# A change to a kernel

A Trainium2 kernel in Tile for eight cores. Each change is traced through the code before it is run; then its result is given, and at the end why.

## The inputs

From the reference program:

~~~python
D_MODEL = 1024
BATCH = 1
SEQ = 512
DEPTH = 2
N_A_LAYERS = DEPTH // 2
N_B_LAYERS = DEPTH - N_A_LAYERS
GDN_HEADS = 8
GDN_DK = 128
GDN_DV = 128
D_QK = GDN_HEADS * GDN_DK
D_VA = GDN_HEADS * GDN_DV
GDN_CONV_CH = 2 * D_QK + D_VA
GDN_IN = 2 * D_QK + 2 * D_VA + 2 * GDN_HEADS
CONV_WIDTH = 4
CHUNK = 64
MLA_HEADS = 8
Q_LORA = 512
KV_LORA = 256
D_NOPE = 128
D_ROPE = 64
D_V = 128
ROPE_THETA = 10000.0
Q_BLOCK = 128
N_EXPERTS = 64
TOP_K = 8
N_GROUPS = 8
TOPK_GROUPS = 4
D_EXPERT = 256
D_SHARED = 256
ROUTED_SCALE = 2.5
EXPERT_BLOCK = 128
DN_ALPHA = (2 * DEPTH) ** 0.25
DN_BETA = (8 * DEPTH) ** -0.25
EPS = 1e-6
LN_EPS = 1e-5
F32 = jnp.float32
kernel_name = 'yoco_gdn_mla_moe_deepnorm'
~~~

The reference program's inputs, by name, type and shape, before any split over the cores:

~~~text
x: bfloat16 [1, 512, 1024]
a_w_in: bfloat16 [1, 1024, 4112]
a_conv_w: bfloat16 [1, 4, 3072]
a_A_log: bfloat16 [1, 8]
a_dt_bias: bfloat16 [1, 8]
a_onorm_w: bfloat16 [1, 128]
a_w_out: bfloat16 [1, 1024, 1024]
b_w_dq: bfloat16 [1, 1024, 512]
b_qnorm_w: bfloat16 [1, 512]
b_w_uq: bfloat16 [1, 512, 1536]
b_w_o: bfloat16 [1, 1024, 1024]
kv_w_dkv: bfloat16 [1024, 320]
kv_norm_w: bfloat16 [256]
kv_w_ukv: bfloat16 [256, 2048]
ln1_g: bfloat16 [2, 1024]
ln1_b: bfloat16 [2, 1024]
ln2_g: bfloat16 [2, 1024]
ln2_b: bfloat16 [2, 1024]
moe_w_router: bfloat16 [2, 1024, 64]
moe_router_bias: bfloat16 [2, 64]
moe_w_gate: bfloat16 [2, 64, 1024, 256]
moe_w_up: bfloat16 [2, 64, 1024, 256]
moe_w_down: bfloat16 [2, 64, 256, 1024]
moe_ws_gate: bfloat16 [2, 1024, 256]
moe_ws_up: bfloat16 [2, 1024, 256]
moe_ws_down: bfloat16 [2, 256, 1024]
~~~

## The kernel

This version passes the check below. Parts that the changes do not touch are left out, as marked.

~~~python
import ml_dtypes
import numpy as np
from concourse import mybir
import concourse.bass as bass
from concourse.kernels.custom_comms.mesh import (
    tile_mesh_allgather_device,
    tile_mesh_alltoall_device,
)
AXES = ("core_a", "core_b", "hbm")
GROUPS = [list(range(8))]
DT = mybir.dt
BF, F16, F32 = DT.bfloat16, DT.float16, DT.float32
Alu = mybir.AluOpType
AF = mybir.ActivationFunctionType
AX = mybir.AxisListType
ALPHA = 4.0 ** 0.25
EPS = 1e-6
LN_EPS = 1e-5
NEG = -1e30
NBUF = 6
CAP = 128
MAXP = 4
def input_shard_spec():
    return {
        "a_A_log": (None, AXES),
        "a_dt_bias": (None, AXES),
        "b_w_uq": (None, None, AXES),
        "kv_w_ukv": (None, AXES),
        "moe_w_gate": (None, AXES, None, None),
        "moe_w_up": (None, AXES, None, None),
        "moe_w_down": (None, AXES, None, None),
    }
def _mask_pack():
    p = np.arange(128)
    j, i = p[:, None], p[None, :]
    m_eq = np.where(i >= j, 0.0, NEG)
    m_el = np.where(i > j, 0.0, NEG)
    m_ca = np.concatenate([np.zeros((128, 384)), np.where(i <= j, 0.0, NEG)], 1)
    lv = []
    for l in range(7):
        b = 1 << l
        lv.append(-((j // (2 * b) == i // (2 * b)) & ((j // b) % 2 == 0) & ((i // b) % 2 == 1)).astype(np.float32))
    sel = [np.repeat((p % 8 == n)[:, None].astype(np.float32), 128, 1) for n in range(8)]
    return np.concatenate([m_eq, m_el, m_ca] + lv + sel, 1).astype(ml_dtypes.bfloat16)
def _parity_pack():
    p, r = np.arange(128)[:, None], np.arange(8)[None, :]
    return np.where(p // 64 == r % 2, 2.5, 0.0).astype(np.float32)
def _rope_pack():
    inv = 1.0 / (10000.0 ** (np.arange(0, 64, 2, dtype=np.float32) / 64))
    ang = (np.arange(512, dtype=np.float32)[:, None] * inv[None, :]).astype(np.float32)
    cos, sin = np.cos(ang).T, np.sin(ang).T
    return np.concatenate([cos, cos, -sin, sin], 0).astype(np.float32)
def kernel(tc, ins, outs):
    nc = tc.nc
    V, S, G, T, D = nc.vector, nc.scalar, nc.gpsimd, nc.tensor, nc.sync
    pid_d = nc.sync.partition_id()
    pid_v = nc.vector.partition_id()
    pid_g = nc.gpsimd.partition_id()
    def bc(ap, shape):
        return ap.to_broadcast(shape)
    def wview(t):
        return t.rearrange("(k p) c -> p k c", p=128)
    with tc.sbuf_pool(name="main", bufs=1) as pool, tc.psum_pool(name="ps", bufs=4) as psum:
        uid = [0]
        SYNC = mybir.DependencyInfo(mybir.DependencyClass.Sync, mybir.DependencyReason.DATA)
        def load(out, in_, after=None, **kw):
            i = D.dma_start(out=out, in_=in_, **kw)
            if after is not None:
                tc.add_manual_dep(i.ins, after.ins.name, SYNC, reason="keep bulk loads off the exchanges")
            return i
        def sb(shape, dt, name):
            return pool.tile(shape, dt, name=name)
        one_tag = [False]
        def ps(shape=(128, 512), dt=F32, tag=None):
            uid[0] += 1
            tag = tag or ("ps" if one_tag[0] else ("ps", "pp", "pq", "pp")[uid[0] % 4])
            return psum.tile(list(shape), dt, name="ps%d" % uid[0], tag=tag, bufs=4 if tag == "pp" else 2)
        S.preload_act_table_set("natural_log_exp_and_others")
        x_tok = pool.tile([128, 4, 1024], BF, name="x_tok", tag="xa")
# ... lines 80 to 83 left out
        wq = pool.tile([128, 8, 4, 128], BF, name="w_in_qkvz", tag="yr")
        def load_w(n):
            D.dma_start(out=wq[:, :, n, :], in_=w_in[:, :, bass.ds(pid_d * 128 + n * 1024, 128)])
# ... lines 87 to 111 left out
        w_out = pool.tile([128, 8, 1024], BF, name="w_out", tag="wo")
        D.dma_start(out=w_out[:], in_=wview(ins["a_w_out"][0]))
        lnrow = sb([70, 128], BF, "lnrow")
        for n, nm in enumerate(["ln1_g", "ln1_b", "ln2_g", "ln2_b"]):
# ... lines 116 to 119 left out
        def load_shared(l, after=None):
            o = moe_w[l]
            o["router"] = pool.tile([128, 8, 64], BF, name="w_router%d" % l, tag="router")
            load(o["router"][:], wview(ins["moe_w_router"][l]), after)
            o["rbias"] = pool.tile([128, 64], BF, name="rbias%d" % l)
            load(o["rbias"][:], ins["moe_router_bias"][l:l + 1, :].to_broadcast([128, 64]), after)
            o["sg"] = pool.tile([128, 8, 256], BF, name="sg%d" % l, tag="sg")
            o["su"] = pool.tile([128, 8, 256], BF, name="su%d" % l, tag="su")
            o["sd"] = pool.tile([128, 2, 1024], BF, name="sd%d" % l, tag="sd")
            load(o["sg"][:], wview(ins["moe_ws_gate"][l]), after)
            load(o["su"][:], wview(ins["moe_ws_up"][l]), after)
            load(o["sd"][:], wview(ins["moe_ws_down"][l]), after)
        def load_gu(l, e, after=None):
            gu = pool.tile([128, 8, 512], BF, name="gu%d_%d" % (e, l), tag="wgu", bufs=NBUF)
            load(gu[:, :, 0:256], wview(ins["moe_w_gate"][l, e]), after)
            load(gu[:, :, 256:512], wview(ins["moe_w_up"][l, e]), after)
            moe_w[l]["gu", e] = gu
        def load_wd(l, e, after=None):
            wd = pool.tile([128, 2, 1024], BF, name="wd%d_%d" % (e, l), tag="wd", bufs=NBUF)
            load(wd[:], wview(ins["moe_w_down"][l, e]), after)
            moe_w[l]["d", e] = wd
        def load_experts(l, es, after=None):
            for e in es:
                load_gu(l, e, after)
                load_wd(l, e, after)
# ... lines 145 to 154 left out
        id_bf = sb([128, 128], BF, "id_bf")
        V.tensor_scalar(id_bf[:], dif[:], 0.0, None, op0=Alu.is_equal)
        id_h = sb([128, 128], F16, "id_h")
# ... lines 158 to 174 left out
        one_h = sb([128, 128], F16, "one_h")
# ... lines 176 to 188 left out
        xds = [nc.dram_tensor("xdram%d" % l, [640, 1024], F16) for l in range(2)]
        yds = [[nc.dram_tensor("ydram%d%s" % (l, t), [640, 1024], F16) for t in "ab"] for l in range(2)]
# ... lines 191 to 198 left out
        def zero_fill(l, after=None):
            load(xds[l][0:128, :], zer[:], after)
            for t in range(2):
                for a in range(5):
                    load(yds[l][t][a * 128:(a + 1) * 128, :], zer[:], after)
        stage = [tc.sbuf_pool(name="gdn", bufs=1)]
        cur = [stage[0].__enter__()]
        def sb(shape, dt, name):
            return cur[0].tile(shape, dt, name=name)
        def next_stage(nm):
            stage[0].__exit__(None, None, None)
            stage[0] = tc.sbuf_pool(name=nm, bufs=1)
            cur[0] = stage[0].__enter__()
# ... lines 212 to 220 left out
        hT = pool.tile([128, 8, 64], F32, name="hT_x", tag="h", bufs=2)
        V.tensor_copy(hT[:], xT[:, :, bass.ds(pid_v * 64, 64)])
        def proj_mm(n, p, ks):
            for k in ks:
                T.matmul(p[:], lhsT=wq[:, k, n, :], rhs=xT[:, k, :], start=(k == 0), stop=(k == 7))
        def conv_in(n, p):
            for w in range(4):
                V.tensor_scalar(diag[:, n, w, :], id_bf[:], cwf[:, n, w:w + 1], None, op0=Alu.mult)
            pr = cur[0].tile([128, 516], F16, name="proj%d" % n, tag="proj", bufs=2)
            G.memset(pr[:, 0:3], 0.0)
            V.tensor_copy(pr[:, 3:515], p[:])
            return pr
        def conv(n, pr, tag=None):
            p2 = ps(tag=tag)
            for w in range(4):
                T.matmul(p2[:], lhsT=diag[:, n, w, :], rhs=pr[:, w:w + 512], start=(w == 0), stop=(w == 3))
            return p2
        def act_silu(n, p2):
            o = sb([128, 512], F16, "qkv%d" % n)
            S.activation(o[:], p2[:], AF.Silu)
            return o
# ... lines 242 to 288 left out
        sqk = cur[0].tile([128, 512], BF, name="sqk", tag="sq")
# ... lines 290 to 296 left out
        CLR, CKD, CGL, CB = 0, 1, 2, 3
# ... lines 298 to 320 left out
        rn = cur[0].tile([128, 2, 512], F32, name="rn")
# ... lines 322 to 326 left out
        EL = sb([128, 512], F16, "EL")
        EQ = sb([128, 512], F16, "EQ")
        RQ = sb([128, 512], F16, "RQ")
# ... lines 330 to 338 left out
        LT = sb([128, 4, 128], F16, "LT")
        V.tensor_tensor(LT[:].rearrange("p a b -> p (a b)"), pKK[:], EL[:], op=Alu.mult)
        for c in range(4):
            cs = slice(c * 128, (c + 1) * 128)
            S.activation(EQ[:, cs], pEQ[:, cs], AF.Exp, bias=ng[:, c:c + 1])
        S.activation(RQ[:], pRQ[:], AF.Exp)
# ... lines 345 to 347 left out
        ltall = pool.tile([128, 7, 4, 128], F16, name="ltall", tag="xa")
        lts = []
        def level_mask(l, eng):
            t = ltall[:, l]
            eng.tensor_tensor(t, LT[:], bc(lvm[:, l:l + 1, :], [128, 4, 128]), op=Alu.mult)
            lts.append(t)
        level_mask(0, V)
        level_mask(1, V)
        for l in range(2, 7):
            level_mask(l, G)
        one_tag[0] = True
        halves = (slice(0, 2), slice(2, 4))
        pA = [ps([128, 2, 128], tag="pp") for _ in halves]
        pT_ = [ps([128, 2, 128], tag="pp") for _ in halves]
        A, Tm = [None, None], [None, None]
        def snap(dst, src, l, q, nm, eng):
            t = cur[0].tile([128, 2, 128], F16, name="%s_%d_%d" % (nm, l, q), tag="%s%d" % (nm, q), bufs=2)
            (S.copy if eng is S else eng.tensor_copy)(t[:], src[:])
            dst[q] = t
        for q, h_ in enumerate(halves):
            id2 = bc(id_h[:].unsqueeze(1), [128, 2, 128])
            T.matmul(pT_[q][:], lhsT=id_h[:], rhs=id2, start=True, stop=False)
            T.matmul(pA[q][:], lhsT=id_h[:], rhs=id2, start=True, stop=False)
            for i in range(2):
                T.matmul(pT_[q][:, i, :], lhsT=lts[0][:, q * 2 + i, :], rhs=id_h[:], start=False, stop=(i == 1))
            T.matmul(pA[q][:], lhsT=id_h[:], rhs=lts[0][:, h_, :], start=False, stop=True)
            snap(Tm, pT_[q], 0, q, "Tm", S)
            snap(A, pA[q], 0, q, "Am", V)
        def fill(l):
            if l == 3:
                held["vc"] = conv(2, pr2, tag="pq")
            elif l == 1:
                for c in range(4):
                    cs = slice(c * 128, (c + 1) * 128)
                    T.transpose(hold("k", [128, 4, 128], F16)[:, c, :], kn[:, cs], id_h[:])
            elif l in (2, 4):
                for c in range(l - 2, l):
                    for k in range(8):
                        T.matmul(hold("z", [128, 4, 128])[:, c, :], lhsT=xT[:, k, c * 128:(c + 1) * 128], rhs=wq[:, k, 3, :],
                                 start=(k == 0), stop=(k == 7))
                if l == 4:
                    T.matmul(hold("nq")[:], lhsT=one_bf[:], rhs=sqq[:], start=True, stop=True)
            elif l == 5:
                for c in range(4):
                    cs = slice(c * 128, (c + 1) * 128)
                    T.transpose(hold("v", [128, 4, 128], F16)[:, c, :], vT[0][:, cs], id_h[:])
        def side_work(l):
            if l == 1:
                S.preload_act_table_set("silu_and_others")
                qT.append(act_silu(0, pqc))
                V.tensor_tensor(kw[:], hold("k")[:], eb(CLR), op=Alu.mult)
            elif l == 2:
                V.tensor_tensor(kd[:], hold("k")[:], eb(CKD), op=Alu.mult)
                V.tensor_tensor(sqq[:], qT[0][:], qT[0][:], op=Alu.mult)
            elif l == 3:
                vT.append(act_silu(2, held["vc"]))
            elif l == 4:
                S.activation(zs[:], hold("z")[:], AF.Silu)
                S.preload_act_table_set("natural_log_exp_and_others")
                S.activation(rn[:, 1, :], hold("nq")[:], AF.Ln, bias=epsc[:, 0:1])
                S.activation(rn16[:, 1, :], rn[:, 1, :], AF.Exp, scale=-0.5, bias=epsc[:, 3:4])
                G.tensor_tensor(zs[:], zs[:], bc(onorm[:].unsqueeze(1), [128, 4, 128]), op=Alu.mult)
            elif l == 5:
                V.tensor_tensor(qn_[:], qT[0][:], rn16[:, 1, :], op=Alu.mult)
                G.tensor_tensor(qg[:], qn_[:], RQ[:], op=Alu.mult)
                V.tensor_tensor(vb[:], hold("v")[:], eb(CB), op=Alu.mult)
            elif l == 6:
                for c in range(4):
                    cs = slice(c * 128, (c + 1) * 128)
                    T.matmul(hold("kq")[:, cs], lhsT=kn[:, cs], rhs=qn_[:, cs], start=True, stop=True)
                V.tensor_tensor(attnT[:], hold("kq")[:], EQ[:], op=Alu.mult)
        sqq = cur[0].tile([128, 512], BF, name="sqq", tag="sq")
# ... lines 420 to 422 left out
        def hold(nm, shape=(128, 512), dt=F32):
            if nm not in held:
                held[nm] = ps(shape, dt, tag="pq")
            return held[nm]
        qn_ = sb([128, 512], F16, "qn_")
        qg = sb([128, 512], F16, "qg")
        kw = pool.tile([128, 4, 128], F16, name="kw", tag="hhi", bufs=2)
        kd = pool.tile([128, 4, 128], F16, name="kd", tag="hhi", bufs=2)
        vb = pool.tile([128, 4, 128], F16, name="vb", tag="hlo", bufs=2)
        attnT = pool.tile([128, 512], F16, name="attnT", tag="hlo", bufs=2)
        eb = lambda n: bc(ecol[:, n, :].unsqueeze(2), [128, 4, 128])
        for l in range(1, 7):
            M1 = [None, None]
            for q in range(2):
                pm = ps([128, 2, 128], tag="ps")
                for i in range(2):
                    T.matmul(pm[:, i, :], lhsT=lts[l][:, q * 2 + i, :], rhs=Tm[q][:, i, :], start=True, stop=True)
                snap(M1, pm, l, q, "M1", S if q and l not in (2, 5) else V)
            fill(l)
            for q in range(2):
# ... lines 443 to 449 left out
                if l < 6:
                    snap(Tm, pT_[q], l, q, "Tm", S if l not in (1, 5) else V)
                snap(A, pA[q], l, q, "Am", V if (q == 0 or l < 6) else S)
            side_work(l)
        one_tag[0] = False
        plr = ps([128, 70], BF)
        T.transpose(plr[:], lnrow[:], id_bf[0:70, 0:70])
        lnpq = pool.tile([128, 70], F32, name="lnpq")
        V.tensor_copy(lnpq[:], plr[:])
# ... lines 459 to 466 left out
        wT = sb([128, 4, 128], F16, "wT")
        S.copy(wT[:], pw[:])
        u = rn[:, 0, :].rearrange("p (a b) -> p a b", a=4)
        vn0 = cur[0].tile([128, 128], F16, name="vn0", tag="vn", bufs=2)
        V.tensor_copy(vn0[:], pu[:, 0, :])
        V.tensor_copy(u[:, 1:4, :], pu[:, 1:4, :])
        ogT = pool.tile([128, 512], F16, name="ogT", tag="oT")
# ... lines 474 to 478 left out
        def put_og(c):
            pT = ps([128, 128], F16)
            T.transpose(pT[:], og[:, c, :], id_h[:])
            S.copy(ogT[:, c * 128:(c + 1) * 128], pT[:])
        for c in range(4):
            cs = slice(c * 128, (c + 1) * 128)
            vn = vn0 if c == 0 else cur[0].tile([128, 128], F16, name="vn%d" % c, tag="vn", bufs=2)
            if c > 0:
# ... lines 487 to 496 left out
            if c < 3:
                S16n = cur[0].tile([128, 128], F16, name="S16_%d" % c, tag="S16_", bufs=2)
                S32n = cur[0].tile([128, 128], F32, name="S32_%d" % c, tag="S32_", bufs=2)
                if c == 0:
                    V.tensor_copy(S16n[:], pS[:])
                    V.tensor_copy(S32n[:], pS[:])
                else:
                    V.scalar_tensor_tensor(S16n[:], S32[:], ecol[:, CGL, c:c + 1], pS[:], op0=Alu.mult, op1=Alu.add)
                    V.scalar_tensor_tensor(S32n[:], S32[:], ecol[:, CGL, c:c + 1], pS[:], op0=Alu.mult, op1=Alu.add)
                S16, S32 = S16n, S32n
            S.activation(sq_j[:], po[:], AF.Square, accum_out=ssq[:, c:c + 1])
            S.activation(rstd[:, c:c + 1], ssq[:, c:c + 1], AF.Ln, scale=1.0 / 128, bias=epsc[:, 0:1])
            S.activation(rstd[:, c:c + 1], rstd[:, c:c + 1], AF.Exp, scale=-0.5)
            V.scalar_tensor_tensor(og[:, c, :], po[:], rstd[:, c:c + 1], zs[:, c, :], op0=Alu.mult, op1=Alu.mult)
            if c > 0:
                put_og(c - 1)
        put_og(3)
        def exchange_heads(oT, nm):
            rec = pool.tile([128, 8, 64], F16, name="rec_" + nm, tag="rec")
            tile_mesh_alltoall_device(tc, rec[:], oT[:].rearrange("p (s t) -> p s t", s=8), "R p S t -> S p R t",
                                      replica_groups=GROUPS)
            return rec
        def out_proj(rec, w):
            p = ps([128, 8, 64])
            got = None
            for d in range(8):
                for h in range(8):
                    i_ = T.matmul(p[:, d, :], lhsT=w[:, h, d * 128:(d + 1) * 128], rhs=rec[:, h, :],
                                  start=(h == 0), stop=(h == 7))
                    got = got or i_
            return p, got
        def layer_norm(h_prev, p, which, l, nm):
            y32 = sb([128, 8, 64], F32, "y32" + nm)
            y16 = pool.tile([128, 8, 64], F16, name="y16" + nm, tag="oT")
            ysq = sb([128, 8, 64], BF, "ysq" + nm)
            st = ps([128, 2, 64])
            for q in range(2):
                hs = slice(q * 4, q * 4 + 4)
                V.scalar_tensor_tensor(y32[:, hs, :], h_prev[:, hs, :], ALPHA, p[:, hs, :], op0=Alu.mult, op1=Alu.add)
                V.tensor_copy(y16[:, hs, :], y32[:, hs, :])
                S.activation(ysq[:, hs, :], y32[:, hs, :], AF.Square)
# ... lines 538 to 549 left out
            S.activation(rs[:], var[:], AF.Ln, bias=epsc[:, 1:2])
            S.activation(rs[:], rs[:], AF.Exp, scale=-0.5)
            h = pool.tile([128, 8, 64], F32, name="h" + nm, tag="h", bufs=2)
            hi = pool.tile([128, 8, 64], F16, name="hhi" + nm, tag="hhi", bufs=2)
            lo = pool.tile([128, 8, 64], F16, name="hlo" + nm, tag="hlo", bufs=2)
            for q in range(2):
                hs = slice(q * 4, q * 4 + 4)
                V.tensor_tensor(y32[:, hs, :], y32[:, hs, :], bc(rs[:].unsqueeze(1), [128, 4, 64]), op=Alu.mult)
                for d in range(q * 4, q * 4 + 4):
                    g_, b_ = lnp[:, 2 * which, l, d:d + 1], lnp[:, 2 * which + 1, l, d:d + 1]
                    if d % 2 == 0:
                        S.activation(h[:, d, :], y32[:, d, :], AF.Identity, scale=g_, bias=b_)
                    else:
                        V.tensor_scalar(h[:, d, :], y32[:, d, :], g_, b_, op0=Alu.mult, op1=Alu.add)
                V.tensor_copy(hi[:, hs, :], h[:, hs, :])
                V.tensor_tensor(lo[:, hs, :], h[:, hs, :], hi[:, hs, :], op=Alu.subtract)
            return h, hi, lo
        def moe(l, h, hi, lo):
            W = moe_w[l]
            nm = "m%d" % l
            got_x = []
            pxs = ps([64, 8, 128], F16)
            for d in range(8):
                T.transpose(pxs[:, d, :], hi[:, d, :], id_h[:])
            xs = sb([64, 1024], F16, "xs" + nm)
            V.tensor_copy(xs[:, 0:512], pxs[:, 0:4, :].rearrange("p a b -> p (a b)"))
            S.copy(xs[:, 512:1024], pxs[:, 4:8, :].rearrange("p a b -> p (a b)"))
            xdram, ydram = xds[l], yds[l]
            tile_mesh_allgather_device(tc, xdram[128:640, :], xs[:], "R p f -> S (R p) f", replica_groups=GROUPS)
            pl = ps([128, 64])
            for half in range(2):
                n = 0
                for src in (hi, lo):
                    for d in range(8):
                        T.matmul(pl[half * 64:half * 64 + 64, :], lhsT=src[:, d, :], rhs=W["router"][:, d, :],
                                 start=(n == 0), stop=(n == 15), tile_position=(0, half * 64))
                        n += 1
            sc = sb([128, 64], F32, "sc" + nm)
            S.activation(sc[:], pl[:], AF.Exp, scale=-1.0)
            S.preload_act_table_set("silu_and_others")
            V.tensor_scalar(sc[:], sc[:], 1.0, None, op0=Alu.add)
            V.reciprocal(sc[:], sc[:])
            bi = sb([128, 64], F32, "bi" + nm)
            V.tensor_tensor(bi[:], sc[:], W["rbias"][:], op=Alu.add)
            m8 = sb([128, 8, 8], F32, "m8" + nm)
            for g in range(8):
                V.max(m8[:, g, :], bi[:, g * 8:(g + 1) * 8])
            gs = sb([128, 8], F32, "gs" + nm)
            V.tensor_tensor(gs[:], m8[:, :, 0], m8[:, :, 1], op=Alu.add)
            gm = sb([128, 8], F32, "gm" + nm)
            V.max(gm[:], gs[:])
            gk = sb([128, 8], F32, "gk" + nm)
            V.tensor_scalar(gk[:], gs[:], gm[:, 3:4], 1.0, op0=Alu.is_ge, op1=Alu.subtract)
            mb = sb([128, 8, 8], F32, "mb" + nm)
            V.scalar_tensor_tensor(mb[:], bc(gk[:].unsqueeze(2), [128, 8, 8]), 1e30, bi[:].rearrange("p (g e) -> p g e", g=8),
                                   op0=Alu.mult, op1=Alu.add)
            t8 = sb([128, 8], F32, "t8" + nm)
            V.max(t8[:], mb[:].rearrange("p g e -> p (g e)"))
            wt = sb([128, 64], F32, "wt" + nm)
            ws = sb([128, 1], F32, "ws" + nm)
            V.scalar_tensor_tensor(wt[:], mb[:].rearrange("p g e -> p (g e)"), t8[:, 7:8], sc[:], op0=Alu.is_ge, op1=Alu.mult,
                                   accum_out=ws[:])
            V.tensor_scalar(ws[:], ws[:], 1e-20, None, op0=Alu.add)
            V.reciprocal(ws[:], ws[:])
            gate = sb([128, 64], F16, "gate" + nm)
            V.tensor_scalar(gate[:], wt[:], ws[:, 0:1], parc[:, 0:1], op0=Alu.mult, op1=Alu.mult)
            grec = sb([128, 8, 8], F16, "grec" + nm)
            tile_mesh_alltoall_device(tc, grec[:], gate[:].rearrange("p (s e) -> p s e", s=8), "R p S e -> S p R e",
                                      replica_groups=GROUPS)
            pgu = ps([128, 4, 64])
            for m in range(4):
                w = W["sg"] if m < 2 else W["su"]
                for d in range(8):
                    T.matmul(pgu[:, m, :], lhsT=w[:, d, (m % 2) * 128:(m % 2 + 1) * 128], rhs=hi[:, d, :],
                             start=(d == 0), stop=(d == 7))
            sgl = sb([128, 2, 64], F32, "sgl" + nm)
            S.activation(sgl[:], pgu[:, 0:2, :], AF.Silu)
            hs = sb([128, 2, 64], F16, "hs" + nm)
            V.tensor_tensor(hs[:], sgl[:], pgu[:, 2:4, :], op=Alu.mult)
            psh = ps([128, 8, 64])
            for d in range(8):
                for m in range(2):
                    T.matmul(psh[:, d, :], lhsT=W["sd"][:, m, d * 128:(d + 1) * 128], rhs=hs[:, m, :],
                             start=(m == 0), stop=(m == 1))
            res = sb([128, 8, 64], F32, "res" + nm)
            V.scalar_tensor_tensor(res[:], psh[:], 1.0 / ALPHA, h[:], op0=Alu.mult, op1=Alu.add)
            tg = sb([128, 4, 8, 2], F16, "tg" + nm)
            G.tensor_copy(tg[:, :, :, 0], bc(tokid[:].unsqueeze(2), [128, 4, 8]))
            g4 = grec[:].rearrange("p (c two) e -> p c two e", two=2)
            got_g = V.tensor_tensor(tg[:, :, :, 1], g4[:, :, 0, :], g4[:, :, 1, :], op=Alu.add)
            load_gu(l, 5, got_g)
            sel = sb([128, 4, 8], F16, "sel" + nm)
            V.tensor_scalar(sel[:], tg[:, :, :, 1], 0.0, None, op0=Alu.is_gt)
            ppos = ps([128, 4, 8])
            T.matmul(ppos[:], lhsT=tri_h[:], rhs=sel[:], start=True, stop=False)
            for c in range(3):
                T.matmul(ppos[:, c + 1:4, :], lhsT=one_h[:], rhs=bc(sel[:, c:c + 1, :], [128, 3 - c, 8]),
                         start=False, stop=(c == 2))
            posm = sb([128, 4, 8], F32, "posm" + nm)
            V.scalar_tensor_tensor(posm[:], ppos[:], 1.0, sel[:], op0=Alu.add, op1=Alu.mult)
            idx = sb([128, 8], DT.int32, "idx" + nm)
            wsl = sb([128, 8], F32, "wsl" + nm)
            pix = ps([128, 8, 2])
            def gather(pm, e_pm, e, px, ix, ws_, tgc, suffix):
                P = cur[0].tile([128, 4, 128], F16, name="P%s%s" % (suffix, nm), tag="P", bufs=2)
                for c in range(4):
                    V.tensor_scalar(P[:, c, :], iota1[:], pm[:, c, e_pm], None, op0=Alu.is_equal)
                for c in range(4):
                    T.matmul(px, lhsT=P[:, c, :], rhs=tgc(c), start=(c == 0), stop=(c == 3))
                V.tensor_scalar(ix, px[:, 0:1], prow[:, 0:1], None, op0=Alu.max)
                V.tensor_copy(ws_, px[:, 1:2])
                xg = cur[0].tile([128, 1024], F16, name="xg%s%s" % (suffix, nm), tag="xg", bufs=7)
                G.indirect_dma_start(out=xg[:], out_offset=None, in_=xdram[:, :],
                                     in_offset=bass.IndirectOffsetOnAxis(ap=ix, axis=0))
                return xg
            def st_in(xg, suffix):
                pxt = ps([128, 8, 128], F16)
                for d in range(8):
                    got_x.append(T.transpose(pxt[:, d, :], xg[:, d * 128:(d + 1) * 128], id_h[:]))
                xt = cur[0].tile([128, 8, 128], F16, name="xt%s%s" % (suffix, nm), tag="xt", bufs=2)
                V.tensor_copy(xt[:, 0:4, :], pxt[:, 0:4, :])
                S.copy(xt[:, 4:8, :], pxt[:, 4:8, :])
                return xt
            def st_gu(xt, gu, ws_, suffix):
                p = ps()
                for d in range(8):
                    T.matmul(p[:], lhsT=xt[:, d, :], rhs=gu[:, d, :], start=(d == 0), stop=(d == 7))
                sl = cur[0].tile([128, 256], F32, name="sl%s%s" % (suffix, nm), tag="sl", bufs=2)
                S.activation(sl[:], p[:, 0:256], AF.Silu)
                hu = cur[0].tile([128, 256], F16, name="hu%s%s" % (suffix, nm), tag="hu", bufs=2)
                V.scalar_tensor_tensor(hu[:], sl[:], ws_, p[:, 256:512], op0=Alu.mult, op1=Alu.mult)
                return hu
            def st_t(hu, suffix):
                p = ps([128, 2, 128], F16)
                for m in range(2):
                    T.transpose(p[:, m, :], hu[:, m * 128:(m + 1) * 128], id_h[:])
                ht = cur[0].tile([128, 2, 128], F16, name="ht%s%s" % (suffix, nm), tag="ht", bufs=2)
                V.tensor_copy(ht[:], p[:])
                return ht
            def st_dn(ht, wd, ix, suffix, table=1):
                Y = cur[0].tile([128, 1024], F16, name="Y%s%s" % (suffix, nm), tag="Y", bufs=4)
                for hh in range(2):
                    p = ps()
                    for m in range(2):
                        T.matmul(p[:], lhsT=ht[:, m, :], rhs=wd[:, m, hh * 512:(hh + 1) * 512],
                                 start=(m == 0), stop=(m == 1))
                    (S.copy if hh else V.tensor_copy)(Y[:, hh * 512:(hh + 1) * 512], p[:])
                G.indirect_dma_start(out=ydram[table][:, :], out_offset=bass.IndirectOffsetOnAxis(ap=ix, axis=0),
                                     in_=Y[:], in_offset=None, compute_op=Alu.add)
            Xg = [gather(posm, slice(e, e + 1), e, pix[:, e, :], idx[:, e:e + 1], wsl[:, e:e + 1],
                         lambda c, e=e: tg[:, c, e, :], "%d" % e) for e in range(8)]
            yrec = pool.tile([128, 8, 1024], F16, name="yrec" + nm, tag="xa")
            def send(table):
                tile_mesh_alltoall_device(tc, yrec[table * 64:table * 64 + 64], ydram[table][128:640, :],
                                          "R (S p) f -> S p R f", replica_groups=GROUPS)
            xt = {0: st_in(Xg[0], "0")}
            load_wd(l, 5, got_x[0])
            hu, ht = {}, {}
            for e in range(9):
                if e < 8:
                    hu[e] = st_gu(xt[e], W["gu", e], wsl[:, e:e + 1], "%d" % e)
                if e > 0:
                    ht[e - 1] = st_t(hu[e - 1], "%d" % (e - 1))
                if e + 1 < 8:
                    xt[e + 1] = st_in(Xg[e + 1], "%d" % (e + 1))
                    if e in (1, 2):
                        load_experts(l, [e + 5], got_x[-1])
                    elif e == 4 and l == 0:
                        load_latent(got_x[-1])
                    elif e == 5 and l == 0:
                        load_experts(1, range(1), got_x[-1])
                if e > 0:
                    st_dn(ht[e - 1], W["d", e - 1], idx[:, e - 1:e], "%d" % (e - 1), 0 if e - 1 in (0, 2, 4) else 1)
                if e == 7:
                    send(0)
            pcnt = ps([128, 8])
            for c in range(4):
                T.matmul(pcnt[0:1, :], lhsT=one_h[:, 0:1], rhs=sel[:, c, :], start=(c == 0), stop=(c == 3))
            npass = sb([1, 9], F32, "npass" + nm)
            V.tensor_scalar(npass[:, 0:8], pcnt[0:1, :], float(CAP), None, op0=Alu.is_gt)
            for k in range(2, MAXP):
                V.scalar_tensor_tensor(npass[:, 0:8], pcnt[0:1, :], float(CAP * k), npass[:, 0:8],
                                       op0=Alu.is_gt, op1=Alu.add)
            V.reduce_max(npass[:, 8:9], npass[:, 0:8], axis=AX.X)
            npi = sb([1, 9], DT.int32, "npi" + nm)
            V.tensor_copy(npi[:], npass[:])
            most = nc.values_load(npi[0:1, 8:9], min_val=0, max_val=MAXP - 1)
            with tc.If(most > 0):
                for e in range(8):
                    n_e = nc.values_load(npi[0:1, e:e + 1], min_val=0, max_val=MAXP - 1)
                    with tc.For_i(0, n_e, 1):
                        V.tensor_scalar(posm[:, :, e], posm[:, :, e], -float(CAP), None, op0=Alu.add)
                        sfx = "f%d" % e
                        W["gu", e] = pool.tile([128, 8, 512], BF, name="gu%s_%d" % (sfx, l), tag="yr")
                        load(W["gu", e][:, :, 0:256], wview(ins["moe_w_gate"][l, e]))
                        load(W["gu", e][:, :, 256:512], wview(ins["moe_w_up"][l, e]))
                        W["d", e] = pool.tile([128, 2, 1024], BF, name="wd%s_%d" % (sfx, l), tag="rec2")
                        load(W["d", e][:], wview(ins["moe_w_down"][l, e]))
                        pixf = ps([128, 2])
                        idxf = cur[0].tile([128, 1], DT.int32, name="idx%s%s" % (sfx, nm), tag="idxf")
                        wsf = cur[0].tile([128, 1], F32, name="wsl%s%s" % (sfx, nm), tag="wslf")
                        xg = gather(posm, slice(e, e + 1), e, pixf[:], idxf[:], wsf[:],
                                    lambda c, e=e: tg[:, c, e, :], sfx)
                        st_dn(st_t(st_gu(st_in(xg, sfx), W["gu", e], wsf[:], sfx), sfx), W["d", e], idxf[:], sfx)
            S.preload_act_table_set("natural_log_exp_and_others")
            send(1)
            pr = ps([128, 8, 64])
            first = []
            for d in range(8):
                for r in range(8):
                    first.append(T.matmul(pr[:, d, :], lhsT=yrec[:, r, d * 128:(d + 1) * 128], rhs=id2h[:],
                             start=(r == 0), stop=(r == 7)))
            return res, pr, first[0]
        lat_w = []
        def load_latent(after):
            w_dqkv = pool.tile([128, 8, 832], BF, name="w_dqkv", tag="wo")
            load(w_dqkv[:, :, 0:512], wview(ins["b_w_dq"][0]), after)
            load(w_dqkv[:, :, 512:832], wview(ins["kv_w_dkv"]), after)
            lat_w.append(w_dqkv)
        def ln_after_moe(l, h, hi, lo, nm):
            res, pr, first = moe(l, h, hi, lo)
            return layer_norm(res, pr, 1, l, nm) + (first,)
        rec0 = exchange_heads(ogT, "a")
        next_stage("moe0")
        p0, got_a = out_proj(rec0, w_out)
        zero_fill(0, got_a)
        load_wd(0, 3, got_a)
        load_experts(0, range(4, 5), got_a)
        h1, h1h, h1l = layer_norm(hT, p0, 0, 0, "a")
        h2, h2h, h2l, got_y = ln_after_moe(0, h1, h1h, h1l, "b")
        load_shared(1, got_y)
        load_experts(1, range(1, 2), got_y)
        next_stage("mla")
        man.__exit__(None, None, None)
        man = tc.manual_schedule(engines={mybir.EngineType.Activation, mybir.EngineType.PE})
        man.__enter__()
        w_dq, w_dkv = lat_w[0][:, :, 0:512], lat_w[0][:, :, 512:832]
        lat = [sb([128, 7, 64], F16, "lat%d" % i) for i in range(2)]
        pc = ps([128, 6, 64])
        pkr = ps([64, 2, 64])
        for m in range(6):
            for si, src in enumerate((h2h, h2l)):
                for d in range(8):
                    lw = w_dq[:, d, m * 128:(m + 1) * 128] if m < 4 else w_dkv[:, d, (m - 4) * 128:(m - 3) * 128]
                    T.matmul(pc[:, m, :], lhsT=lw, rhs=src[:, d, :], start=(si == 0 and d == 0), stop=(si == 1 and d == 7))
        for sw in range(2):
            for half in range(2):
                sh = half ^ sw
                for si, src in enumerate((h2h, h2l)):
                    for d in range(8):
                        T.matmul(pkr[half * 32:(half + 1) * 32, sw, :], lhsT=w_dkv[:, d, 256 + sh * 32:256 + sh * 32 + 32],
                                 rhs=src[:, d, :], start=(si == 0 and d == 0), stop=(si == 1 and d == 7),
                                 tile_position=(0, half * 32))
        rloc = sb([128, 64], F32, "rloc")
        G.tensor_copy(rloc[:], rope[:, bass.ds(pid_g * 64, 64)])
        rsin = sb([64, 64], F32, "rsin")
        G.tensor_copy(rsin[:], rloc[64:128, :])
# ... lines 807 to 819 left out
        lrs = sb([128, 2, 64], F32, "lrs")
        S.activation(lrs[:, 0, :], pst[:, 0, :], AF.Ln, scale=1.0 / 512, bias=epsc[:, 0:1])
        S.activation(lrs[:, 1, :], pst[:, 1, :], AF.Ln, scale=1.0 / 256, bias=epsc[:, 0:1])
        S.activation(lrs[:], lrs[:], AF.Exp, scale=-0.5)
        kr1 = sb([64, 2, 64], F32, "kr1")
        V.tensor_tensor(kr1[:, 0, :], pkr[:, 0, :], rloc[0:64, :], op=Alu.mult)
        V.tensor_tensor(kr1[:, 1, :], pkr[:, 1, :], rsin[:], op=Alu.mult)
        kr2 = sb([64, 64], F32, "kr2")
        G.tensor_tensor(kr2[:], kr1[:, 0, :], kr1[:, 1, :], op=Alu.add)
        krl = sb([64, 64], F16, "krl")
        G.tensor_copy(lat[0][0:64, 6, :], kr2[:])
# ... lines 831 to 835 left out
        V.tensor_tensor(lc[:, 4:6, :], lc[:, 4:6, :], bc(lrs[:, 1:2, :], [128, 2, 64]), op=Alu.mult)
        S.copy(lat[0][:, 0:6, :], lc[:])
        lall = [pool.tile([128, 8, 7, 64], F16, name="lall%d" % i, tag=("xa", "yr")[i]) for i in range(2)]
        tile_mesh_allgather_device(tc, lall[0][:], lat[0][:], "R p k t -> S p R k t", replica_groups=GROUPS)
# ... lines 840 to 860 left out
        w_o = pool.tile([128, 8, 1024], BF, name="w_o", tag="wo")
        load(w_o[:], wview(ins["b_w_o"][0]), got_lat)
        load_experts(1, range(2, 3), got_lat)
        qh = [[sb([128, 512], F16, "qh%d%d" % (a, b)) for b in range(2)] for a in range(2)]
        kh = [sb([128, 512], F16, "kh%d" % b) for b in range(2)]
        vtk = sb([128, 4, 128], F16, "vtk")
        S.copy(vtk[:], pvv[:])
        S.copy(kh[0][:], pkn[:])
        V.tensor_tensor(kh[1][:], pkn[:], kh[0][:], op=Alu.subtract)
        S.copy(qh[0][0][:], pq[:])
        V.tensor_tensor(qh[0][1][:], pq[:], qh[0][0][:], op=Alu.subtract)
        qr32 = sb([128, 512], F32, "qr32")
        V.tensor_tensor(qr32[:], pqr[:], rope[:], op=Alu.mult)
        S.copy(qh[1][0][:], qr32[:])
        V.tensor_tensor(qh[1][1][:], qr32[:], qh[1][0][:], op=Alu.subtract)
        khr = lambda part, b, nk: kh[b][:, 0:nk] if part == 0 else lall[b][:, 0:nk // 64, 6, :]
        oT = pool.tile([128, 512], F16, name="oT", tag="oT")
        SCALE = 192.0 ** -0.5
# ... lines 879 to 882 left out
        for i in blocks:
            T.matmul(sc_ps[i][:, 0:(i + 1) * 128], lhsT=id_bf[:], rhs=caus[:, (3 - i) * 128:512], start=True, stop=False)
        for part in range(2):
            for i in blocks:
                nk = (i + 1) * 128
                qs = slice(i * 128, (i + 1) * 128)
                for n, (a, b) in enumerate(((0, 0), (0, 1), (1, 0))):
                    T.matmul(sc_ps[i][:, 0:nk], lhsT=qh[part][a][:, qs], rhs=khr(part, b, nk), start=False,
                             stop=(part == 1 and n == 2))
        def soft_a(i):
            nk = (i + 1) * 128
            p = sc_ps[i]
            mx = sb([128, 2], F32, "mx%d" % i)
            V.reduce_max(mx[:, 0:1], p[:, 0:nk], axis=AX.X)
            V.tensor_scalar(mx[:, 1:2], mx[:, 0:1], -SCALE, None, op0=Alu.mult)
            pe = cur[0].tile([128, 512], F32, name="pe%d" % i, tag="pe", bufs=2)
            sm = sb([128, 2], F32, "sm%d" % i)
            S.activation(pe[:, 0:nk], p[:, 0:nk], AF.Exp, scale=SCALE, bias=mx[:, 1:2], accum_out=sm[:, 0:1])
            V.reciprocal(sm[:, 1:2], sm[:, 0:1])
            pn = cur[0].tile([128, 512], F16, name="pn%d" % i, tag="pn", bufs=2)
            V.tensor_scalar(pn[:, 0:nk], pe[:, 0:nk], sm[:, 1:2], None, op0=Alu.mult)
            pns[i] = pn
        def soft_b(i):
            pt = ps([128, 4, 128], F16)
            for c in range(i + 1):
                T.transpose(pt[:, c, :], pns[i][:, c * 128:(c + 1) * 128], id_h[:])
            pTs = cur[0].tile([128, 4, 128], F16, name="pTs%d" % i, tag="pTs", bufs=2)
            S.copy(pTs[:, 0:i + 1, :], pt[:, 0:i + 1, :])
            pns[i] = pTs
        def soft_c(i):
            po = ps([128, 128])
            for c in range(i + 1):
                T.matmul(po[:], lhsT=vtk[:, c, :], rhs=pns[i][:, c, :], start=(c == 0), stop=(c == i))
            V.tensor_copy(oT[:, i * 128:(i + 1) * 128], po[:])
# ... lines 917 to 927 left out
        soft_c(0)
        man.__exit__(None, None, None)
        man = tc.manual_schedule(engines={mybir.EngineType.Activation})
        man.__enter__()
        rec1 = exchange_heads(oT, "b")
        next_stage("moe1")
        p1, got_o = out_proj(rec1, w_o)
        load_experts(1, range(3, 5), got_o)
        h3, h3h, h3l = layer_norm(h2, p1, 0, 1, "c")
        h4, _, _, _ = ln_after_moe(1, h3, h3h, h3l, "d")
        of = pool.tile([64, 1024], BF, name="of", tag="h", bufs=2)
        for hh in range(2):
            p = ps([64, 4, 128])
            for d in range(4):
                T.transpose(p[:, d, :], h4[:, hh * 4 + d, :], idf)
            (V.tensor_copy if hh else S.copy)(of[:, hh * 512:(hh + 1) * 512], p[:].rearrange("p a b -> p (a b)"))
        oall = pool.tile([64, 8, 1024], BF, name="oall", tag="xa")
        tile_mesh_allgather_device(tc, oall[:], of[:], "R p f -> S p R f", replica_groups=GROUPS)
        for hh in range(2):
            (D if hh else S).dma_start(out=outs[0][0].rearrange("(r p) f -> p r f", p=64)[:, hh * 4:hh * 4 + 4, :],
                                       in_=oall[:, hh * 4:hh * 4 + 4, :])
        man.__exit__(None, None, None)
        stage[0].__exit__(None, None, None)
~~~

## The check

Each version is built for the chip and then run in the instruction-level simulator with its race detector on. The run must end, and the outputs must be finite and agree with the reference within bounds. A version can fail by a data race, a semaphore race, a deadlock, NaN or inf, wrong values, a read of memory that it has not written, or a refusal by the build. The simulator fills memory that was never written with NaN and refuses most reads of bytes that still belong to an earlier tile. Tile gives a tile its slot at its first write; tiles of one tag take their slots in the order in which the code first writes them, while other ready work may be reordered; a deadlock over slots is found when the kernel is built.

## Change 1, to the kernel above

~~~diff
--- before.py
+++ after.py
@@ -658,7 +658,7 @@
                     T.matmul(px, lhsT=P[:, c, :], rhs=tgc(c), start=(c == 0), stop=(c == 3))
                 V.tensor_scalar(ix, px[:, 0:1], prow[:, 0:1], None, op0=Alu.max)
                 V.tensor_copy(ws_, px[:, 1:2])
-                xg = cur[0].tile([128, 1024], F16, name="xg%s%s" % (suffix, nm), tag="xg", bufs=7)
+                xg = cur[0].tile([128, 1024], F16, name="xg%s%s" % (suffix, nm), tag="xg", bufs=6 if l else 7)
                 G.indirect_dma_start(out=xg[:], out_offset=None, in_=xdram[:, :],
                                      in_offset=bass.IndirectOffsetOnAxis(ap=ix, axis=0))
                 return xg
@@ -696,37 +696,123 @@
                     (S.copy if hh else V.tensor_copy)(Y[:, hh * 512:(hh + 1) * 512], p[:])
                 G.indirect_dma_start(out=ydram[table][:, :], out_offset=bass.IndirectOffsetOnAxis(ap=ix, axis=0),
                                      in_=Y[:], in_offset=None, compute_op=Alu.add)
-            Xg = [gather(posm, slice(e, e + 1), e, pix[:, e, :], idx[:, e:e + 1], wsl[:, e:e + 1],
-                         lambda c, e=e: tg[:, c, e, :], "%d" % e) for e in range(8)]
+            Xg = []
+            def look(e):
+                Xg.append(gather(posm, slice(e, e + 1), e, pix[:, e, :], idx[:, e:e + 1], wsl[:, e:e + 1],
+                                 lambda c, e=e: tg[:, c, e, :], "%d" % e))
+            man_moe = tc.manual_schedule(engines={mybir.EngineType.PE, mybir.EngineType.DVE})
+            man_moe.__enter__()
+            look(0)
+            pcnt = ps([128, 8])
+            for c in range(4):
+                T.matmul(pcnt[0:1, :], lhsT=one_h[:, 0:1], rhs=sel[:, c, :], start=(c == 0), stop=(c == 3))
+            ncl = sb([1, 8], DT.int32, "ncl" + nm)
+            V.tensor_scalar(ncl[:], pcnt[0:1, :], 1.0, float(CAP), op0=Alu.max, op1=Alu.min)
+            npass = sb([1, 9], F32, "npass" + nm)
+            V.tensor_scalar(npass[:, 0:8], pcnt[0:1, :], float(CAP), None, op0=Alu.is_gt)
+            for e in range(1, 5):
+                look(e)
             yrec = pool.tile([128, 8, 1024], F16, name="yrec" + nm, tag="xa")
             def send(table):
                 tile_mesh_alltoall_device(tc, yrec[table * 64:table * 64 + 64], ydram[table][128:640, :],
                                           "R (S p) f -> S p R f", replica_groups=GROUPS)
-            xt = {0: st_in(Xg[0], "0")}
+            def dyn(ap, e, eng=T):
+                return ap.shape_from_register(eng.shape_register(e))
+            if l:
+                slu = [[sb([128, 2, 128], F16, "slu%d%d" % (i, j)) for j in range(2)] for i in range(2)]
+                for t in slu[0] + slu[1]:
+                    G.memset(t[:], 0.0)
+            def ex_regs(e):
+                for eng in (T, S):
+                    n_e = eng.value_load(ncl[0:1, e:e + 1], min_val=1, max_val=CAP)
+                    eng.move_shape([eng.shape_register(e)], [[(1, n_e)] if eng is T else [(1, n_e), (128, 2)]])
+            def ex_in(e):
+                xt = cur[0].tile([128, 8, 128], BF if l else F16, name="xt%d%s" % (e, nm), tag="xt", bufs=2)
+                p = ps([128, 8, 128], F16)
+                for d in range(8):
+                    got_x.append(T.transpose(p[:, d, :], Xg[e][:, d * 128:(d + 1) * 128], id_h[:]))
+                V.tensor_copy(xt[:, 0:4, :], p[:, 0:4, :])
+                S.copy(xt[:, 4:8, :], p[:, 4:8, :])
+                return xt
+            def ex_gu(e):
+                p = ps()
+                if l == 0:
+                    for d in range(8):
+                        T.matmul(p[:], lhsT=xt[e][:, d, :], rhs=W["gu", e][:, d, :], start=(d == 0), stop=(d == 7))
+                else:
+                    for m in range(4):
+                        for d in range(8):
+                            T.matmul(dyn(p[:, m * 128:(m + 1) * 128], e), lhsT=W["gu", e][:, d, m * 128:(m + 1) * 128],
+                                     rhs=dyn(xt[e][:, d, :], e), start=(d == 0), stop=(d == 7))
+                if l == 0:
+                    sl = cur[0].tile([128, 256], F32, name="sl%d%s" % (e, nm), tag="sl", bufs=2)
+                    S.activation(sl[:], p[:, 0:256], AF.Silu)
+                    return sl[:], p[:, 256:512]
+                g, u = slu[e % 2]
+                pv = p[:].rearrange("q (m f) -> q m f", m=4)
+                S.activation(dyn(g[:], e, S), dyn(pv[:, 0:2, :], e, S), AF.Silu)
+                S.activation(dyn(u[:], e, S), dyn(pv[:, 2:4, :], e, S), AF.Copy)
+                return g[:].rearrange("p m f -> p (m f)"), u[:].rearrange("p m f -> p (m f)")
+            def ex_hu(e, g, u):
+                t = cur[0].tile([128, 2, 128], F16, name="hu%d%s" % (e, nm), tag="hu", bufs=2)
+                V.tensor_tensor(t[:].rearrange("p m f -> p (m f)"), g, u, op=Alu.mult)
+                return t
+            def ex_t(e):
+                p = ps([128, 2, 128], F16)
+                for m in range(2):
+                    T.transpose(p[:, m, :], hu[e][:, m, :], id_h[:])
+                ht = cur[0].tile([128, 2, 128], F16, name="ht%d%s" % (e, nm), tag="ht", bufs=2)
+                V.tensor_copy(ht[:], p[:])
+                hu[e] = ht
+            def ex_dn(e, table):
+                Y = cur[0].tile([128, 1024], F16, name="Y%d%s" % (e, nm), tag="Y", bufs=4)
+                for hh in range(2):
+                    p = ps()
+                    for m in range(2):
+                        T.matmul(p[:], lhsT=hu[e][:, m, :], rhs=W["d", e][:, m, hh * 512:(hh + 1) * 512],
+                                 start=(m == 0), stop=(m == 1))
+                    if hh:
+                        S.activation(Y[:, 512:1024], p[:], AF.Copy, scale=wsl[:, e:e + 1])
+                    else:
+                        V.tensor_scalar(Y[:, 0:512], p[:], wsl[:, e:e + 1], None, op0=Alu.mult)
+                G.indirect_dma_start(out=ydram[table][:, :], out_offset=bass.IndirectOffsetOnAxis(ap=idx[:, e:e + 1], axis=0),
+                                     in_=Y[:], in_offset=None, compute_op=Alu.add)
+            xt, hu = {}, {}
+            if l:
+                ex_regs(0)
+            xt[0] = ex_in(0)
             load_wd(l, 5, got_x[0])
-            hu, ht = {}, {}
-            for e in range(9):
-                if e < 8:
-                    hu[e] = st_gu(xt[e], W["gu", e], wsl[:, e:e + 1], "%d" % e)
+            look(5)
+            for e in range(8):
+                gu_ps = ex_gu(e)
+                if e > 0 and l == 0:
+                    ex_t(e - 1)
+                if e == 0:
+                    look(6)
+                if e + 1 < 8:
+                    xt[e + 1] = ex_in(e + 1)
+                hu[e] = ex_hu(e, *gu_ps)
+                if e == 0:
+                    look(7)
+                if e in (1, 2):
+                    load_experts(l, [e + 5], got_x[-1])
+                elif e == 4 and l == 0:
+                    load_latent(got_x[-1])
+                elif e == 5 and l == 0:
+                    load_experts(1, range(1), got_x[-1])
                 if e > 0:
-                    ht[e - 1] = st_t(hu[e - 1], "%d" % (e - 1))
-                if e + 1 < 8:
-                    xt[e + 1] = st_in(Xg[e + 1], "%d" % (e + 1))
-                    if e in (1, 2):
-                        load_experts(l, [e + 5], got_x[-1])
-                    elif e == 4 and l == 0:
-                        load_latent(got_x[-1])
-                    elif e == 5 and l == 0:
-                        load_experts(1, range(1), got_x[-1])
-                if e > 0:
-                    st_dn(ht[e - 1], W["d", e - 1], idx[:, e - 1:e], "%d" % (e - 1), 0 if e - 1 in (0, 2, 4) else 1)
+                    ex_dn(e - 1, 0 if e - 1 in (0, 2, 4) else 1)
+                if l and e + 1 < 8:
+                    ex_regs(e + 1)
                 if e == 7:
                     send(0)
+            if l == 0:
+                ex_t(7)
+            ex_dn(7, 1)
+            man_moe.__exit__(None, None, None)
             pcnt = ps([128, 8])
             for c in range(4):
                 T.matmul(pcnt[0:1, :], lhsT=one_h[:, 0:1], rhs=sel[:, c, :], start=(c == 0), stop=(c == 3))
-            npass = sb([1, 9], F32, "npass" + nm)
-            V.tensor_scalar(npass[:, 0:8], pcnt[0:1, :], float(CAP), None, op0=Alu.is_gt)
             for k in range(2, MAXP):
                 V.scalar_tensor_tensor(npass[:, 0:8], pcnt[0:1, :], float(CAP * k), npass[:, 0:8],
                                        op0=Alu.is_gt, op1=Alu.add)
~~~

### Trace

1. The hunks.
- `gather`: tag "xg" has 6 slots when l=1 and 7 when l=0.
- `Xg` is now filled by `look(e)` calls, spread through the work. `man_moe` puts PE and DVE in code order.
- `pcnt` is computed early as well as late. `ncl` (int32 [1,8]) is new, and `npass[:,0:8]` gets its first write earlier.
- `slu` is four F16 tiles [128,2,128], for l=1 only.
- `ex_regs`, `ex_in`, `ex_gu`, `ex_hu`, `ex_t` and `ex_dn` replace the `st_*` calls in the main loop. The `st_*` functions stay for the fallback.
- With l=1, gate/up is computed with the weights stationary and n_e token columns moving. The gate weight moves from `hu` to the evacuation of `Y`.
- The late `npass` allocation and first write are removed.

2. Slots of "xg". For l=1, looks 0..4 take five slots and `look(5)` takes the sixth after `ex_in(0)`. `look(6)` needs xg0 released; its readers are the eight transposes of `ex_in(0)`, already earlier on PE. `look(7)` needs xg1, whose readers are in `ex_in(1)`, also earlier in code order (`ex_in(e + 1)`, then `ex_hu`, then `look(7)`). For l=0 only `look(7)` reuses a slot, that of xg0. The fallback asks for the same count because `l` is the same. No circular wait arises.

3. Does ordered PE and DVE work close a cycle through "P"? `look(0)` writes P0 on DVE, PE multiplies it, and DVE writes `ix` and `ws_`. P2 waits for the matmuls of `look(0)`, which need only P0 and `tg`. Each wait points backwards in the code.

4. PSUM tags rotate ps, pp, pq, pp, with 2, 4 and 2 slots. Let `pix` be tile k. It lives until the last DVE reads of `look(7)`. Then `pcnt` is k+1, `ex_in(0)` k+2, `ex_gu(0)` k+3 and `ex_in(1)` k+4, of the same tag as `pix`. Even in a two-slot tag, `pix` and k+4 fit together. `pcnt` is released by the `ncl` and `npass` writes before looks 1..4. `ex_gu(0)` stays until `ex_hu(0)` (l=0) or the two activations (l=1), and no third tile of one two-slot tag is needed before then.

A middle trip, l=0, e=4: PE runs gu(4), t(3), in(5), dn(3) twice. DVE runs copy of t(3), copy of in(5), hu(4), half of Y(3). t(3) needs `hu[3]`, finished in the previous trip. The five tiles span all the tags, and each older tile of a tag has its readers earlier. At the last trip, gu(7), t(6), hu(7), dn(6), then `ex_t(7)` and `ex_dn(7,1)` follow. Nothing waits on something later.

5. Weights. gu6 is loaded at e=1 after `ex_in(2)`, and its slot comes from gu0, read in trip 0. wd6 needs wd0, read by `ex_dn(0)` in trip 1. That work does not wait for wd6, so the load waits and then proceeds. At e=2, gu7 and wd7 behave likewise with gu1 and wd1. wd5 follows `got_x[0]`, appended inside `ex_in(0)` before its use.

6. Shapes for l=1. lhsT is `W["gu", e][:, d, m * 128:...]` ([128 d, 128 f]); rhs is n_e columns of `xt`. The output is [f, n_e], with m=0,1 gate and m=2,3 up. Both operands are BF. The group m=0 ends before m=1 starts in the same bank. The Trainium skill's PSUM page says `first_mm` clears bits over the bank but not data, so finished columns survive. The down projection takes `hu[e][:, m, :]`, [f, token], directly as lhsT, so the absence of `ex_t` is consistent.

7. Columns n_e..127 of `p` are never written for l=1: are they read? `S.activation(dyn(g[:], e, S), dyn(pv[:, 0:2, :], e, S), AF.Silu)` uses (1,n_e),(128,2), which matches the inner token step and the step of 128 between m blocks. The tail of PSUM is therefore not read. The tail of `slu` is zero from `G.memset`, or expert e-2's finite values. With n_0=80 and n_2=50, columns 50..79 at e=2 are stale. Their `Y` rows are multiplied by `wsl`, and for slots above the count no P column matches, so px is 0 and `wsl` is 0. Their index is `prow` by the max. The rows add zero; the stale values are harmless.

8. Is `ncl` correct and early enough? It is max(count,1), min 128, from `pcnt[0:1, :]` on DVE, one PSUM input, int32 output in SBUF. `ex_regs(0)` follows it in code. Each expert has its own register index on PE and ACT, so no register is rewritten under a pending use; `ex_regs(e+1)` precedes `ex_gu(e+1)`. Slots are contiguous from 1, so n_e columns cover all tokens up to 128, and a larger count goes to the fallback as before. How many shape registers an engine has, the Trainium skill does not say.

9. WAR on `slu`: `ex_hu(e)` reads before the activations of e+2 write the same pair. These are ordinary tile accesses, whose dependency Tile records. `ex_hu` takes one PSUM input for l=0 (`sl` in SBUF, `p[:, 256:512]`) and two SBUF inputs starting at partition 0 for l=1, so the rule of one PSUM input holds.

10. Values. Weighting at `Y` by `wsl[:, e:e + 1]`, a [128,1] fp32 scalar, equals weighting `hu`, since it is per token, and there `Y` has tokens on partitions. `xt` becomes BF for l=1, a relative rounding of about 2^-9 in the routed term; the weights are BF already and `of` is BF. The bound is not printed, so a small risk remains. `AF.Copy` appears in every activation set by the skill's ScalarE page, so the silu set serves it.

11. `npass`: the early write gives count>128, the late loop adds k=2,3 from a fresh `pcnt`, and `reduce_max` follows. The bytes are written before each read. `send(0)` still comes after the accumulates of experts 0, 2 and 4; `ex_dn(7,1)` and the fallback write table 1 before `send(1)`.

12. Space: l=1 gains 4 × 512 = 2048 bytes per partition and loses one `xg` slot, 1024 × 2 = 2048 bytes. `ncl` adds a small tile in both layers. The total cannot be formed because of left-out lines.

13. Weighing: no certain fault was met. The riskiest new access is the register-shaped read of `p` and partial write of `slu`; it is closed by the matching n_e in `ex_regs`, the `G.memset`, and the zero `wsl`. Remaining doubt lies in the register-shaped operands at build, nested manual scheduling, and the BF rounding. The forecast is a pass.

Verdict before the run: it passes the check (chance of passing: 70 in 100).

### Result

The version passed the check.

## Why change 1 passed

A near version read memory that it had not written, or went out of bounds:

~~~text
concourse.bass_interp.WorkerFailure: Worker process crashed during simulation: 1 (exit code 1), 2 (exit code 1), 3 (exit code 1), 4 (exit code 1), 5 (exit code 1), 6 (exit code 1), 7 (exit code 1), 8 (exit code 1)
Worker 1 raised RuntimeError: Attempt to read data for psum tensor ps70_1224 (id: 70) accessed memory that's potentially conflicting with
- ps46_723 (line 77, id: 46)
- ps62_909 (line 77, id: 62)
~~~

From that version to this one (the hunks that bear on the fault; 3 others are left out):

~~~diff
--- before.py
+++ after.py
@@ -717,18 +717,21 @@
                 tile_mesh_alltoall_device(tc, yrec[table * 64:table * 64 + 64], ydram[table][128:640, :],
                                           "R (S p) f -> S p R f", replica_groups=GROUPS)
-            def dyn(ap, e):
-                return ap.shape_from_register(T.shape_register(e))
+            def dyn(ap, e, eng=T):
+                return ap.shape_from_register(eng.shape_register(e))
+            if l:
+                slu = [[sb([128, 2, 128], F16, "slu%d%d" % (i, j)) for j in range(2)] for i in range(2)]
+                for t in slu[0] + slu[1]:
+                    G.memset(t[:], 0.0)
             def ex_regs(e):
-                n_e = T.value_load(ncl[0:1, e:e + 1], min_val=1, max_val=CAP)
-                T.move_shape([T.shape_register(e)], [[(1, n_e)]])
+                for eng in (T, S):
+                    n_e = eng.value_load(ncl[0:1, e:e + 1], min_val=1, max_val=CAP)
+                    eng.move_shape([eng.shape_register(e)], [[(1, n_e)] if eng is T else [(1, n_e), (128, 2)]])
             def ex_in(e):
                 xt = cur[0].tile([128, 8, 128], BF if l else F16, name="xt%d%s" % (e, nm), tag="xt", bufs=2)
-                for half in range(2):
-                    p = ps([128, 4, 128])
-                    for d in range(4):
-                        c0 = (half * 4 + d) * 128
-                        got_x.append(T.matmul(dyn(p[:, d, :], e), lhsT=Xg[e][:, c0:c0 + 128],
-                                              rhs=dyn(id_bf[:, 0:128], e), start=True, stop=True))
-                    (S.copy if half else V.tensor_copy)(xt[:, half * 4:half * 4 + 4, :], p[:])
+                p = ps([128, 8, 128], F16)
+                for d in range(8):
+                    got_x.append(T.transpose(p[:, d, :], Xg[e][:, d * 128:(d + 1) * 128], id_h[:]))
+                V.tensor_copy(xt[:, 0:4, :], p[:, 0:4, :])
+                S.copy(xt[:, 4:8, :], p[:, 4:8, :])
                 return xt
             def ex_gu(e):
@@ -742,10 +745,16 @@
                             T.matmul(dyn(p[:, m * 128:(m + 1) * 128], e), lhsT=W["gu", e][:, d, m * 128:(m + 1) * 128],
                                      rhs=dyn(xt[e][:, d, :], e), start=(d == 0), stop=(d == 7))
-                sl = cur[0].tile([128, 256], F32, name="sl%d%s" % (e, nm), tag="sl", bufs=2)
-                S.activation(sl[:], p[:, 0:256], AF.Silu)
-                return p, sl
-            def ex_hu(e, p, sl):
+                if l == 0:
+                    sl = cur[0].tile([128, 256], F32, name="sl%d%s" % (e, nm), tag="sl", bufs=2)
+                    S.activation(sl[:], p[:, 0:256], AF.Silu)
+                    return sl[:], p[:, 256:512]
+                g, u = slu[e % 2]
+                pv = p[:].rearrange("q (m f) -> q m f", m=4)
+                S.activation(dyn(g[:], e, S), dyn(pv[:, 0:2, :], e, S), AF.Silu)
+                S.activation(dyn(u[:], e, S), dyn(pv[:, 2:4, :], e, S), AF.Copy)
+                return g[:].rearrange("p m f -> p (m f)"), u[:].rearrange("p m f -> p (m f)")
+            def ex_hu(e, g, u):
                 t = cur[0].tile([128, 2, 128], F16, name="hu%d%s" % (e, nm), tag="hu", bufs=2)
-                V.tensor_tensor(t[:].rearrange("p m f -> p (m f)"), sl[:], p[:, 256:512], op=Alu.mult)
+                V.tensor_tensor(t[:].rearrange("p m f -> p (m f)"), g, u, op=Alu.mult)
                 return t
             def ex_t(e):
~~~

The easiest place to break is a read wider than a register-shaped PSUM write. With l=1, `T.matmul(dyn(p[:, m * 128:(m + 1) * 128], e), ...)` writes only n_e of each 128 columns. The next reads, `S.activation(dyn(g[:], e, S), dyn(pv[:, 0:2, :], e, S), AF.Silu)` and the `AF.Copy` of `pv[:, 2:4, :]`, take the same n_e, which `ex_regs` loads on both T and S. `ex_hu` then reads all 128 columns, but from `slu`, which `G.memset(t[:], 0.0)` filled.

The near version lacked this. Its `ex_in` wrote `dyn(p[:, d, :], e)` and copied `p[:]`. Its `ex_gu` read `p[:, 0:256]`, and `ex_hu` read `p[:, 256:512]`. The message says ps70_1224 was read where bytes may conflict with ps46_723 and ps62_909: the tail past n_e still belonged to earlier tiles. Likely the `ex_in` copy met it first; the message names no reading line. Now `ex_in` transposes all 128 columns.

The deciding rule, that the simulator refuses most reads of bytes that still belong to an earlier tile, comes from the check and the message. The stale tail that remains in `slu` is finite and meets a zero `wsl`, provided the left-out `iota1` is as its use implies.

On a chip. No chip run of this version is shown, and a pass in the simulator leaves that open.

The trace in hindsight. The forecast was right. Step 7 decided it: it asked whether columns n_e..127 of `p` are read and closed this with the matching shapes, the memset and the zero `wsl`. One statement in step 7 is too narrow: from e=4 on, the tail of `slu` may also hold values of expert e-4 or e-6, where the counts between were smaller; those are finite too, so its conclusion stands. Recounted: four `slu` tiles of 2 × 128 × 2 = 512 bytes make 2048, equal to one `xg` slot of 1024 × 2; five PSUM tiles per middle trip at l=0; `pix` k to `ex_in(1)` k+4. Step 7 leaned on the left-out `iota1` and `prow`. The result settles, for the build and simulator, the shape registers, the nested manual scheduling, the space and the BF rounding. No step named the full-width transposes in `ex_in` as a protection.

To carry over. When a matmul's output is cut to a register-held count, follow every reader of that PSUM tile and check that it uses the same count, or that the buffer it reads at full width was filled beforehand.
